# A change to a kernel

A Trainium2 kernel in Tile for eight cores. Each change is traced through the code before it is run; then its result is given, and at the end why.

## The inputs

From the reference program:

~~~python
D_MODEL = 2048
BATCH = 1
SEQ = 256
DEPTH = 2
N_A_LAYERS = max(1, DEPTH // 2)
N_B_LAYERS = DEPTH - N_A_LAYERS
D_SGU = D_MODEL
SGU_CHUNK = 128
SGU_GROUPS = 16
SGU_GROUP_DIM = D_SGU // SGU_GROUPS
HEAD_DIM = 128
N_HEADS = D_MODEL // HEAD_DIM
MOBA_BLOCK = 256
MOBA_TOPK = 3
Q_CHUNK = 8
D_FF = -(-8 * D_MODEL // (3 * 256)) * 256
EPS = 1e-6
kernel_name = "yoco_sgu_moba_hybrid"
_drawn_inputs = setup_float32
def setup_float32(seed: int = 0) -> dict:
    key = jax.random.key(0)
    ks = iter(jax.random.split(key, 32))
    f32 = jnp.float32
    nrm = lambda shape, scale: jax.random.normal(next(ks), shape, f32) * scale
    gain = lambda shape: 1.0 + 0.02 * jax.random.normal(next(ks), shape, f32)
    return {
        "x": jax.random.normal(next(ks), (BATCH, SEQ, D_MODEL), f32),
        "a_norm": gain((N_A_LAYERS, D_MODEL)),
        "a_w_in": nrm((N_A_LAYERS, D_MODEL, 2 * D_SGU), D_MODEL ** -0.5),
        "a_ln_g": gain((N_A_LAYERS, D_SGU)),
        "a_ln_b": nrm((N_A_LAYERS, D_SGU), 0.02),
        "a_w_s": nrm((N_A_LAYERS, SGU_GROUPS, SGU_CHUNK, SGU_CHUNK), SGU_CHUNK ** -0.5),
        "a_b_s": gain((N_A_LAYERS, SGU_GROUPS, SGU_CHUNK)),
        "a_w_out": nrm((N_A_LAYERS, D_SGU, D_MODEL), D_SGU ** -0.5),
        "kv_norm": gain((D_MODEL,)),
        "w_k": nrm((D_MODEL, D_MODEL), D_MODEL ** -0.5),
        "w_v": nrm((D_MODEL, D_MODEL), D_MODEL ** -0.5),
        "k_norm": gain((HEAD_DIM,)),
        "b_norm": gain((N_B_LAYERS, D_MODEL)),
        "b_w_q": nrm((N_B_LAYERS, D_MODEL, D_MODEL), D_MODEL ** -0.5),
        "b_q_norm": gain((N_B_LAYERS, HEAD_DIM)),
        "b_w_o": nrm((N_B_LAYERS, D_MODEL, D_MODEL), D_MODEL ** -0.5),
        "ffn_norm": gain((DEPTH, D_MODEL)),
        "ffn_w_gate": nrm((DEPTH, D_MODEL, D_FF), D_MODEL ** -0.5),
        "ffn_w_up": nrm((DEPTH, D_MODEL, D_FF), D_MODEL ** -0.5),
        "ffn_w_down": nrm((DEPTH, D_FF, D_MODEL), D_FF ** -0.5),
    }
def setup_float32(seed=0):
    import zlib
    import numpy as np
    out = dict(_drawn_inputs(seed))
    spreads = {}
    factors = {'a_norm': 3.049,
     'a_ln_g': 7.11,
     'a_ln_b': 6.998,
     'a_b_s': 4.636,
     'kv_norm': 8.0,
     'k_norm': 8.0,
     'b_norm': 8.0,
     'b_q_norm': 8.0,
     'ffn_norm': 3.37}
    for name, (base, spread) in spreads.items():
        noise = np.random.default_rng([zlib.crc32(name.encode()), seed]).standard_normal(out[name].shape)
        drawn = base * np.exp(spread * noise) if base else spread * noise
        out[name] = __import__('jax').numpy.asarray(drawn.astype(out[name].dtype))
    for name, factor in factors.items():
        out[name] = (out[name] * factor).astype(out[name].dtype)
    return out
def setup_inputs():
    return {k: jnp.asarray(v).astype(jnp.bfloat16) for k, v in setup_float32(0).items()}
~~~

## The kernel

This version passes the check below.

~~~python
from concourse import mybir, bass, masks
CORES = ("core_a", "core_b", "hbm")
EPS = 1e-6
def input_shard_spec():
    return {
        "a_ln_g": (None, CORES),
        "a_ln_b": (None, CORES),
        "a_w_s": (None, CORES, None, None),
        "a_b_s": (None, CORES, None),
        "a_w_out": (None, None, CORES),
        "w_k": (None, CORES),
        "w_v": (None, CORES),
        "b_w_q": (None, None, CORES),
        "b_w_o": (None, None, CORES),
        "ffn_norm": (None, CORES),
        "ffn_w_gate": (None, None, CORES),
        "ffn_w_up": (None, None, CORES),
    }
def kernel(tc, ins, outs):
    nc = tc.nc
    BF, F32, HF = mybir.dt.bfloat16, mybir.dt.float32, mybir.dt.float16
    A = mybir.ActivationFunctionType
    O = mybir.AluOpType
    X = mybir.AxisListType.X
    ET = mybir.EngineType
    CH = (0, 1)
    RSQ = 2048 ** -0.5
    import contextlib
    with contextlib.ExitStack() as es:
        wp = es.enter_context(tc.sbuf_pool(name="wp", bufs=1))
        sp = es.enter_context(tc.sbuf_pool(name="sp", bufs=2))
        mm = es.enter_context(tc.psum_pool(name="mm", bufs=4))
        tr = es.enter_context(tc.psum_pool(name="tr", bufs=2))
        st = es.enter_context(tc.psum_pool(name="st", bufs=2))
        es.enter_context(tc.manual_schedule(engines={ET.PE, ET.Activation, ET.DVE, ET.Pool, ET.SP}))
        win_t = wp.tile([128, 8192], BF, name="win")
        win = win_t[:].rearrange("p (k c) -> p k c", c=512)
        wout = wp.tile([128, 16, 256], BF, name="wout")
        gu = wp.tile([128, 16, 1408], BF, name="gu")
        dn = wp.tile([128, 12288], BF, name="dn")
        qh = wp.tile([128, 12288], BF, name="qh")
        wo = wout
        qkv = qh[:].rearrange("p (k c) -> p k c", c=768)
        x_t = wp.tile([128, 6144], BF, name="x_t")
        xn0 = wp.tile([128, 2048], BF, name="xn0")
        aa_t = wp.tile([128, 4096], BF, name="aa_t")
        hg = [x_t[:, 0:6144].rearrange("p (r i s) -> p r i s", r=8, i=6), qh[:, 0:6144].rearrange("p (r i s) -> p r i s", r=8, i=6)]
        dn0 = dn[:].rearrange("p (i c) -> p i c", c=2048)
        dn1 = dn[:].rearrange("p (r i c) -> p r i c", r=8, i=6)
        ag1 = [wp.tile([128, 8, 2, 128], BF, name=f"ag1_{c}") for c in CH]
        ag2 = [wp.tile([128, 8, 2, 128], BF, name=f"ag2_{c}") for c in CH]
        ag3 = [wp.tile([128, 8, 2, 128], BF, name=f"ag3_{c}") for c in CH]
        aa = [aa_t[:, c * 2048:(c + 1) * 2048].rearrange("p (j r f) -> p j r f", j=2, r=8) for c in CH]
        part_ = [win_t[:, 4096 + c * 2048:4096 + (c + 1) * 2048].rearrange("p (j r f) -> p j r f", j=2, r=8) for c in CH]
        wf = win_t[:, 0:4096].bitcast(F32)
        su_, gl_ = [wf[:, q * 768:(q + 1) * 768].rearrange("p (i s) -> p i s", i=6) for q in range(2)]
        pe_ = wf[:, 1536:2048].rearrange("p (h k) -> p h k", h=2)
        ga = [t[:].rearrange("p r i f -> p r (i f)") for t in ag3]
        bnr = [wp.tile([128, 8, 6], F32, name=f"bnr{c}") for c in CH]
        srow = [[wp.tile([8, 128], F32, name=f"srow{k}_{c}") for c in CH] for k in range(3)]
        ident = wp.tile([128, 128], BF, name="ident")
        idf = wp.tile([128, 128], F32, name="idf")
        ones = wp.tile([128, 128], BF, name="ones")
        onesf = wp.tile([128, 128], F32, name="onesf")
        tri = wp.tile([128, 128], F32, name="tri")
        cmask = wp.tile([128, 128], BF, name="cmask")
        masks.make_identity(nc, ident[:])
        warm = gu[:, 15, 0:512]
        nc.vector.memset(warm, 1.0)
        for _ in range(14):
            wps = st.tile([128, 512], F32, name="wps", tag="st")
            nc.tensor.matmul(wps[:], lhsT=warm[:, 0:128], rhs=warm, start=True, stop=True)
        nc.vector.memset(onesf[:], 1.0)
        nc.vector.memset(ones[:], 1.0)
        shared = [qh, x_t, *ag1, *ag2, *ag3, aa_t, *bnr, *srow[0], *srow[1], *srow[2]]
        NS = 40
        cc = es.enter_context(tc.collective(replica_groups=[list(range(8))], shared_outs=[t[:] for t in shared], sems=NS))
        sems = list(cc.sems)
        def bcast(dst, src, tens, pat="R p i s -> S p R i s", kind="repeat"):
            sem = sems.pop(0)
            inc = cc.remote_dma_broadcast_einops(dst, src, remote_sem=sem, **{kind: pat})
            cc.wait_inc(sem, inc, acquire=[dst])
        masks.make_identity(nc, idf[:])
        mh = wp.tile([128, 4], F32, name="mh")
        nc.vector.memset(mh[:], -0.5)
        def rsqrt(o, i, n=1):
            nc.gpsimd.tensor_tensor(o, i, mh[:, 0:n], O.pow)
        def bcast_row(r):
            d = sp.tile([128, 128], F32, name="dg", tag="w5", bufs=3)
            nc.vector.tensor_scalar(d[:], idf[:], r, None, O.mult)
            rp = st.tile([128, 512], F32, name="rp", tag="st")
            nc.tensor.matmul(rp[:, 0:128], lhsT=onesf[:], rhs=d[:], start=True, stop=True)
            return rp
        masks.make_causal_mask(nc, cmask[:], -1e30)
        nc.gpsimd.memset(tri[:], 1.0)
        nc.gpsimd.affine_select(out=tri[:], in_=tri[:], compare_op=O.is_ge, fill=0.0, base=0, pattern=[[1, 128]], channel_multiplier=-1)
        x = ins["x"][0]
        nc.scalar.preload_act_table(A.Gelu_apprx_tanh)
        xn = [xn0[:], x_t[:, 0:2048]]
        for h in range(2):
            nc.sync.dma_start(out=xn[0][:, h * 1024:(h + 1) * 1024], in_=x[0:128, h * 1024:(h + 1) * 1024])
        pid = nc.sync.partition_id()
        G = wp.tile([54, 128], BF, name="G")
        rowv = lambda a: a.rearrange("(r f) -> r f", f=128)
        nc.scalar.dma_start(out=G[0:16, :], in_=rowv(ins["a_norm"][0]))
        ws = wp.tile([128, 2, 128], BF, name="ws")
        lng = wp.tile([128, 256], BF, name="lng")
        lnb = wp.tile([128, 256], BF, name="lnb")
        bsr = wp.tile([1, 256], BF, name="bsr")
        def late_loads(part):
            if part == 0:
                nc.gpsimd.dma_start(out=ws[:], in_=ins["a_w_s"][0].rearrange("g t s -> t g s"))
                nc.gpsimd.dma_start(out=G[48:52, :], in_=ins["ffn_norm"].rearrange("l (r f) -> (l r) f", f=128))
                nc.gpsimd.dma_start(out=bsr[:], in_=ins["a_b_s"][0].flatten().unsqueeze(0))
                return
            nc.gpsimd.dma_start(out=lng[:], in_=ins["a_ln_g"][0].partition_broadcast(128))
            nc.gpsimd.dma_start(out=lnb[:], in_=ins["a_ln_b"][0].partition_broadcast(128))
            nc.gpsimd.dma_start(out=G[16:32, :], in_=rowv(ins["b_norm"][0]))
            nc.gpsimd.dma_start(out=G[32:48, :], in_=rowv(ins["kv_norm"]))
            nc.gpsimd.dma_start(out=G[52:53, :], in_=rowv(ins["k_norm"]))
            nc.gpsimd.dma_start(out=G[53:54, :], in_=rowv(ins["b_q_norm"][0]))
        kview = lambda a: a.rearrange("(k p) c -> p k c", p=128)
        xown = [wp.tile([128, 256], BF, name=f"xown{c}") for c in CH]
        def load_k(dst, src, step):
            for k in range(0, 16, step):
                nc.sync.dma_start(out=dst[:, k:k + step, :], in_=src[:, k:k + step, :])
        wi = kview(ins["a_w_in"][0])
        for k in range(0, 16, 4):
            if k == 12:
                nc.sync.dma_start(out=xn[1], in_=x[128:256, :])
            for h in range(2):
                nc.sync.dma_start(out=win[:, k:k + 4, h * 256:(h + 1) * 256],
                                  in_=wi[:, k:k + 4, bass.ds(pid * 256 + h * 2048, 256)])
        for c in CH:
            nc.sync.dma_start(out=xown[c][:], in_=x[c * 128:(c + 1) * 128, bass.ds(pid * 256, 256)])
        load_k(wout, kview(ins["a_w_out"][0]), 4)
        def load_gu(l):
            g, u = kview(ins["ffn_w_gate"][l]), kview(ins["ffn_w_up"][l])
            for (lo, hi), (ul, uh) in (((0, 256), (0, 320)), ((256, 704), (320, 704))):
                st_ = 4 if hi == 256 else 2
                for k in range(0, 16, st_):
                    nc.sync.dma_start(out=gu[:, k:k + st_, lo:hi], in_=g[:, k:k + st_, lo:hi])
                    nc.sync.dma_start(out=gu[:, k:k + st_, 704 + ul:704 + uh], in_=u[:, k:k + st_, ul:uh])
        load_gu(0)
        for i in range(5):
            nc.sync.dma_start(out=dn0[:, i, :], in_=ins["ffn_w_down"][0][bass.ds(pid * 704 + i * 128, 128), :])
        nc.sync.dma_start(out=dn0[0:64, 5, :], in_=ins["ffn_w_down"][0][bass.ds(pid * 704 + 640, 64), :])
        for j, w in enumerate((ins["b_w_q"][0], ins["w_k"], ins["w_v"])):
            wv = kview(w)
            for k in range(0, 16, 4):
                nc.sync.dma_start(out=qkv[:, k:k + 4, j * 256:(j + 1) * 256], in_=wv[:, k:k + 4, :])
        gT = wp.tile([128, 54], F32, name="gT")
        an, bn, kvn, fn, kg, qg = gT[:, 0:16], gT[:, 16:32], gT[:, 32:48], gT[:, 48:52], gT[:, 52:53], gT[:, 53:54]
        def gains(lo, hi):
            p = tr.tile([128, 1024], BF, name="gtp", tag="tr")
            nc.tensor.transpose(p[:, 0:hi], G[0:hi, :], ident[0:hi, 0:hi])
            nc.vector.tensor_copy(gT[:, lo:hi], p[:, lo:hi])
        xT, rsn, rsb, cmp_ = [None, None], [None, None], [None, None], [None, None]
        rr_ = [None, None]
        def stage0_ss(c):
            ss = sp.tile([128, 2], F32, name="ss")
            junk = ag3[c][:].rearrange("p r i s -> p (r i s)")
            nc.scalar.activation(junk[:, 0:1024], xn[c][:, 0:1024], A.Square, scale=RSQ, accum_out=ss[:, 0:1])
            nc.vector.scalar_tensor_tensor(junk[:, 1024:2048], xn[c][:, 1024:2048], 1.0 / 2048, xn[c][:, 1024:2048], O.mult, O.mult, accum_out=ss[:, 1:2])
            m = sp.tile([128, 1], F32, name="rm")
            nc.vector.scalar_tensor_tensor(m[:], ss[:, 0:1], EPS, ss[:, 1:2], O.add, O.add)
            r = sp.tile([128, 1], F32, name="rr")
            rsqrt(r[:], m[:])
            rr_[c] = r
        def stage0(c):
            r = rr_[c]
            if c == 0:
                gains(0, 16)
            db = sp.tile([128, 128], BF, name="db")
            nc.vector.tensor_scalar(db[:], ident[:], r[:], None, O.mult)
            xT[c] = x_t[:, 2048 + c * 2048:2048 + (c + 1) * 2048].bitcast(HF).rearrange("p (k s) -> p k s", k=16)
            for h in range(4):
                p = tr.tile([128, 4, 128], F32, name="xtp", tag="tr")
                for k in range(4):
                    nc.tensor.matmul(p[:, k, :], lhsT=xn[c][:, (h * 4 + k) * 128:(h * 4 + k + 1) * 128], rhs=db[:], start=True, stop=True)
                if h % 2 == 0:
                    nc.vector.tensor_tensor(xT[c][:, h * 4:h * 4 + 4, :], p[:],
                                            an[:, h * 4:h * 4 + 4].unsqueeze(2).to_broadcast([128, 4, 128]), O.mult)
                else:
                    for k in range(4):
                        nc.scalar.activation(xT[c][:, h * 4 + k, :], p[:, k, :], A.Copy, scale=an[:, h * 4 + k:h * 4 + k + 1])
            rb = sp.tile([128, 1], BF, name="rb")
            nc.vector.tensor_copy(rb[:], r[:])
            rf = sp.tile([128, 1], F32, name="rf")
            nc.vector.tensor_copy(rf[:], rb[:])
            nc.vector.reciprocal(rf[:], rf[:])
            rsn[c] = wp.tile([128, 1], F32, name=f"rsn{c}")
            nc.vector.tensor_tensor(rsn[c][:], rf[:], r[:], O.mult)
        def stage0b(c):
            rp = bcast_row(rsn[c][:])
            rsb[c] = wp.tile([128, 128], F32, name=f"rsb{c}")
            nc.vector.tensor_copy(rsb[c][:], rp[:, 0:128])
        uT, vv, xo = [None] * 2, [None] * 2, [None] * 2
        def stage1(c):
            up = mm.tile([128, 512], F32, name="up", tag="mm")
            vp = mm.tile([128, 512], F32, name="vp", tag="mm")
            for k in range(16):
                f = dict(start=k == 0, stop=k == 15)
                for m in range(2):
                    nc.tensor.matmul(up[:, m * 128:(m + 1) * 128], lhsT=win[:, k, m * 128:(m + 1) * 128], rhs=xT[c][:, k, :],
                                     start=k == 0 and m == 0, stop=k == 15 and m == 1)
                nc.tensor.matmul(vp[:, 0:256], lhsT=xT[c][:, k, :], rhs=win[:, k, 256:512], **f)
                if k == 4:
                    stage0b(c)
                if k == 10 and c == 0:
                    stage0_ss(1)
                if k % 4 == 3 and k < 15:
                    yield "pe", 1.05
            vv[c] = sp.tile([128, 256], F32, name=f"vv{c}", tag="vv")
            nc.scalar.activation(vv[c][:], vp[:, 0:256], A.Gelu_apprx_tanh, scale=rsn[c][:])
            bs = sp.tile([128, 6], F32, name="bs")
            nc.vector.bn_stats(bs[:], vv[c][:])
            bcast(bnr[c][:], bs[:], bnr[c], "R p f -> S p R f")
            ut = sp.tile([128, 256], F32, name="ut", tag="w1", bufs=2)
            nc.vector.tensor_tensor(ut[:].rearrange("p (m s) -> p m s", m=2), up[:, 0:256].rearrange("p (m s) -> p m s", m=2),
                                    rsb[c][:].unsqueeze(1).to_broadcast([128, 2, 128]), O.mult)
            uT[c] = sp.tile([128, 256], F32, name=f"uT{c}", tag="uT")
            nc.scalar.activation(uT[c][:], ut[:], A.Gelu_apprx_tanh)
            yield "pe", 1.05
            yield "lat", 3.7
            yield from stage_mix(c)
        xg = [None] * 2
        def make_xg(c, r, gain):
            xg[c] = sp.tile([128, 2, 128], F32, name=f"xg{c}", tag=f"xg{c}", bufs=1)
            for m in range(2):
                nc.vector.tensor_scalar(xg[c][:, m, :], r[:, m, :], gain[:, m:m + 1], None, O.mult)
        def own_x(c):
            p = tr.tile([128, 2, 128], BF, name="xop", tag="tr")
            for m in range(2):
                nc.tensor.transpose(p[:, m, :], xown[c][:, m * 128:(m + 1) * 128], ident[:])
            xo[c] = sp.tile([128, 2, 128], F32, name=f"xo{c}", tag=f"xr{c}")
            nc.vector.tensor_copy(xo[c][:], p[:])
            make_xg(c, xo[c], fn[:, 0:2])
        wT = wp.tile([128, 2, 128], BF, name="wT")
        def setup_ws():
            p = tr.tile([128, 2, 128], BF, name="wsp", tag="tr")
            for g in range(2):
                nc.tensor.transpose(p[:, g, :], ws[:, g, :], ident[:])
            nc.vector.tensor_tensor(wT[:], p[:], tri[:].unsqueeze(1).to_broadcast([128, 2, 128]), O.mult)
        def stage_mix(c):
            mp = mm.tile([128, 512], F32, name="mp", tag="mm")
            for g in range(2):
                nc.tensor.matmul(mp[:, g * 128:(g + 1) * 128], lhsT=ones[0:1, :], rhs=bsr[:, g * 128:(g + 1) * 128], start=g == 0, stop=False)
            ag = sp.tile([128, 2], F32, name="ag")
            nc.vector.bn_aggr(ag[:], bnr[c][:])
            rs = sp.tile([128, 1], F32, name="rs")
            nc.vector.tensor_scalar(ag[:, 1:2], ag[:, 1:2], EPS, None, O.add)
            rsqrt(rs[:], ag[:, 1:2])
            t = sp.tile([128, 256], F32, name="nt", tag="w1", bufs=2)
            nc.vector.scalar_tensor_tensor(t[:], vv[c][:], ag[:, 0:1], lng[:], O.subtract, O.mult)
            n = sp.tile([128, 256], HF, name="nn", tag="w3", bufs=3)
            nc.vector.scalar_tensor_tensor(n[:], t[:], rs[:], lnb[:], O.mult, O.add)
            yield "lat", 1.3
            for g in range(2):
                nc.tensor.matmul(mp[:, g * 128:(g + 1) * 128], lhsT=n[:, g * 128:(g + 1) * 128], rhs=wT[:, g, :], start=False, stop=g == 1)
            y = sp.tile([128, 2, 128], BF, name="y", tag="snd", bufs=4)
            nc.vector.tensor_tensor(y[:].rearrange("p g t -> p (g t)"), mp[:, 0:256], uT[c][:], O.mult)
            bcast(ag1[c][:], y[:], ag1[c])
            yield "pe", 0.2
        mb, rn = [None] * 2, [None] * 2
        def stats(c, r, srow_c, nat=False):
            yield "lat", 0.8
            sq = sp.tile([128, 2, 128], BF, name="sq", tag="w3", bufs=3)
            nc.scalar.activation(sq[:], r[:], A.Square, scale=RSQ)
            p = st.tile([128, 512], F32, name="sqp", tag="st")
            for m in range(2):
                nc.tensor.matmul(p[0:1, 0:128], lhsT=ones[:, 0:1], rhs=sq[:, m, :], start=m == 0, stop=m == 1)
            rr = sp.tile([1, 128], F32, name="srs")
            nc.vector.tensor_copy(rr[:], p[0:1, 0:128])
            bcast(srow_c[:], rr[:], srow_c, "R p f -> S (R p) f")
            yield "lat", 4.5
            p = st.tile([128, 512], F32, name="rsp", tag="st")
            nc.tensor.matmul(p[:, 0:1], lhsT=srow_c[:], rhs=onesf[0:8, 0:1], start=True, stop=True)
            m = sp.tile([128, 1], F32, name="rm")
            nc.vector.tensor_scalar(m[:], p[:, 0:1], EPS, None, O.add)
            rn[c] = sp.tile([128, 1], F32, name="rn")
            rsqrt(rn[c][:], m[:])
            if nat:
                mb[c] = sp.tile([128, 2], F32, name="mb")
                nc.vector.tensor_scalar(mb[c][:, 0:1], m[:], EPS, None, O.mult)
                nc.vector.tensor_tensor(mb[c][:, 1:2], m[:], rn[c][:], O.mult)
            yield "lat", 1.2
            rp = bcast_row(rn[c][:])
            rsb[c] = sp.tile([128, 128], F32, name="rsb_")
            nc.vector.tensor_copy(rsb[c][:], rp[:, 0:128])
            yield "pe", 0.3
            yield "set", ("rsb", c)
        xr = [None] * 2
        def stage_out(c, w, src, dst, gain, srow_c, name, res):
            p = mm.tile([128, 512], F32, name="op", tag="mm")
            s = sp.tile([128, 2, 128], BF, name="sx", tag="snd", bufs=4)
            for m in range(2):
                for k in range(16):
                    nc.tensor.matmul(p[:, m * 128:(m + 1) * 128], lhsT=w[:, k, m * 128:(m + 1) * 128],
                                     rhs=src[:, k // 2, k % 2, :], start=k == 0, stop=k == 15)
                nc.vector.scalar_tensor_tensor(s[:, m, :], p[:, m * 128:(m + 1) * 128], gain[:, m:m + 1], xg[c][:, m, :], O.mult, O.add)
                if m == 0:
                    yield "pe", 1.05
            bcast(dst[:], s[:], dst)
            r = sp.tile([128, 2, 128], F32, name=f"{name}{c}", tag=f"xr{c}")
            nc.vector.tensor_tensor(r[:], p[:, 0:256].rearrange("p (m s) -> p m s", m=2), res[:], O.add)
            xr[c] = r
            yield "pe", 1.05
            yield "clear", ("rsb", c)
            yield "spawn", stats(c, r, srow_c)
        hT = [None] * 2
        def stage_gu(c, src, srow_c, l):
            h = hT[c] = sp.tile([128, 6, 128], BF, name="hT")
            su = su_
            ga_ = gl_
            def evac(i, p):
                P = 128 if i < 5 else 64
                g = sp.tile([128, 128], F32, name="sc", tag="w5", bufs=3)
                nc.vector.tensor_tensor(g[0:P, :], p[0:P, 0:128], rsb[c][0:P, :], O.mult)
                t = sp.tile([128, 128], F32, name="tt")
                nc.scalar.activation(t[0:P, :], g[0:P, :], A.Tanh, scale=0.5)
                if i < 5:
                    nc.vector.tensor_tensor(su[64:128, i, :], p[0:64, 128:256], rsb[c][0:64, :], O.mult)
                    nc.vector.tensor_tensor(su[0:64, i + 1, :], p[64:128, 128:256], rsb[c][64:128, :], O.mult)
                else:
                    nc.vector.tensor_tensor(su[0:64, 0, :], p[64:128, 0:128], rsb[c][64:128, :], O.mult)
                nc.vector.scalar_tensor_tensor(ga_[0:P, i, :], t[0:P, :], 1.0, g[0:P, :], O.add, O.mult)
                if i > 0:
                    nc.vector.scalar_tensor_tensor(h[0:P, i, :], ga_[0:P, i, :], 0.5, su[0:P, i, :], O.mult, O.mult)
                if i == 5:
                    nc.vector.scalar_tensor_tensor(h[:, 0, :], ga_[:, 0, :], 0.5, su[:, 0, :], O.mult, O.mult)
                if l == 0 and not c:
                    pass
                if l == 1 and i in (2, 4):
                    bcast(hg[c][:, :, i - 1:i + 1, :], h[:, i - 1:i + 1, :], qh)
                if l == 1 and i == 5:
                    bcast(hg[c][:, :, 0, :], h[:, 0, :], qh, "R p s -> S p R s")
                    bcast(hg[c][0:64, :, 5, :], h[0:64, 5, :], qh, "R p s -> S p R s")
            todo = []
            for i in range(6):
                if l == 0 and c == 0:
                    yield "at", (0, 23.0, 26.0, 31.0, 33.0, 35.0)[i]
                p = mm.tile([128, 512], F32, name="gp", tag="mm")
                cols = (i * 128, 768 + i * 128) if i < 5 else (640,)
                for m, lo in enumerate(cols):
                    for k in range(16):
                        nc.tensor.matmul(p[:, m * 128:(m + 1) * 128], lhsT=gu[:, k, lo:lo + 128],
                                         rhs=src[:, k // 2, k % 2, :], start=k == 0, stop=k == 15)
                todo.append((i, p))
                if ("rsb", c) in flags:
                    for a in todo:
                        evac(*a)
                    todo = []
                elif i == 1:
                    yield "pe", 2.1
                    yield "wait", ("rsb", c)
                    for a in todo:
                        evac(*a)
                    todo = []
                    continue
                if l == 0:
                    scale_qkv()
                yield "pe", 2.1 if i < 5 else 1.05
            assert not todo
        def stage_down0(c):
            h = hT[c]
            part = part_[c]
            for j in range(2):
                for b in range(2):
                    p = mm.tile([128, 512], F32, name="dp", tag="mm")
                    for r in range(4):
                        m = 2 * (4 * b + r) + j
                        for i in (1, 2, 3, 4, 5, 0):
                            K = 128 if i < 5 else 64
                            nc.tensor.matmul(p[:, r * 128:(r + 1) * 128], lhsT=dn0[0:K, i, m * 128:(m + 1) * 128], rhs=h[0:K, i, :],
                                             start=i == 1, stop=i == 0)
                    dst = part[:, j, 4 * b:4 * b + 4, :].rearrange("p r s -> p (r s)")
                    if b == 0:
                        nc.scalar.activation(dst, p[:], A.Copy)
                    else:
                        nc.scalar.activation(dst[:, 0:256], p[:, 0:256], A.Copy)
                        nc.vector.tensor_copy(dst[:, 256:512], p[:, 256:512])
                    if b == 1:
                        bcast(aa[c][:, j, :, :], part[:, j, :, :], aa[c], "R p S f -> S p R f", "rearrange")
                    yield "pe", 1.6
        def stage_sum0(c, dst, srow_c):
            r = sp.tile([128, 2, 128], F32, name=f"x2_{c}", tag=f"xr{c}")
            s = sp.tile([128, 2, 128], BF, name="sx", tag="snd", bufs=4)
            for j in range(2):
                red = sp.tile([128, 128], F32, name="red", tag="w5", bufs=3)
                nc.vector.tensor_reduce(red[:], aa[c][:, j, :, :].rearrange("p r s -> p s r"), X, O.add)
                nc.vector.tensor_tensor(s[:, j, :], red[:], xr[c][:, j, :], O.add)
                nc.vector.tensor_tensor(r[:, j, :], red[:], xr[c][:, j, :], O.add)
                if j == 0:
                    yield "lat", 1.6
            bcast(dst[:], s[:], dst)
            xr[c] = r
            make_xg(c, r, fn[:, 2:4])
            yield "clear", ("rsb", c)
            yield "spawn", stats(c, r, srow_c, True)
        kT = wp.tile([128, 2, 256], HF, name="kT")
        vN = wp.tile([128, 2, 256], BF, name="vN")
        qT, rq = [None] * 2, [None] * 2
        QKG = wp.tile([128, 1], F32, name="QKG")
        sk = [0]
        def scale_qkv():
            if sk[0] == 0:
                nc.vector.tensor_scalar(QKG[:], qg, kg, 128 ** -0.5, O.mult, O.mult)
            for k in (sk[0], sk[0] + 1):
                if k < 16:
                    nc.vector.tensor_scalar(qkv[:, k, 0:256], qkv[:, k, 0:256], bn[:, k:k + 1], None, O.mult)
                    nc.vector.tensor_scalar(qkv[:, k, 256:768], qkv[:, k, 256:768], kvn[:, k:k + 1], None, O.mult)
            sk[0] += 2
        def stage_qkv(c, src):
            p = mm.tile([128, 4, 128], F32, name="qp", tag="mm")
            for m in range(4):
                for k in range(16):
                    nc.tensor.matmul(p[:, m, :], lhsT=qkv[:, k, m * 128:(m + 1) * 128], rhs=src[:, k // 2, k % 2, :], start=k == 0, stop=k == 15)
                if m < 3:
                    yield "pe", 1.05
            sq = sp.tile([128, 4, 128], BF, name="qsq", bufs=1)
            nc.scalar.activation(sq[:], p[:], A.Square, scale=128 ** -0.5)
            yield "pe", 1.05
            pv = mm.tile([128, 512], F32, name="pv", tag="mm")
            for k in range(16):
                nc.tensor.matmul(pv[:, 0:256], lhsT=src[:, k // 2, k % 2, :], rhs=qkv[:, k, 512:768], start=k == 0, stop=k == 15)
                if k == 7:
                    yield "pe", 1.05
            yield "pe", 1.05
            p2 = st.tile([128, 512], F32, name="qp2", tag="st")
            for m in range(4):
                nc.tensor.matmul(p2[:, m:m + 1], lhsT=sq[:, m, :], rhs=ones[:, 0:1], start=True, stop=True)
            yield "wait", ("rsb", c)
            t = sp.tile([128, 4], F32, name="qt", bufs=1)
            nc.vector.tensor_scalar(t[:], p2[:, 0:4], mb[c][:, 0:1], None, O.add)
            rq[c] = sp.tile([128, 4], F32, name="rq")
            rsqrt(rq[c][:], t[:], 4)
            ks = sp.tile([128, 2, 128], F32, name="ks", bufs=1)
            nc.scalar.activation(ks[:], p[:, 2:4, :], A.Copy, scale=QKG[:])
            qT[c] = sp.tile([128, 2, 128], HF, name="qT")
            nc.vector.tensor_tensor(qT[c][:], p[:, 0:2, :], rsb[c][:].unsqueeze(1).to_broadcast([128, 2, 128]), O.mult)
            nc.scalar.activation(vN[:, c, :], pv[:, 0:256], A.Copy, scale=rn[c][:])
            dk = sp.tile([128, 2, 128], F32, name="dk", bufs=1)
            for h in range(2):
                nc.vector.tensor_scalar(dk[:, h, :], idf[:], rq[c][:, 2 + h:3 + h], None, O.mult)
            nc.vector.tensor_scalar(rq[c][:, 0:2], rq[c][:, 0:2], mb[c][:, 1:2], None, O.mult)
            yield "lat", 1.5
            kb = st.tile([128, 512], F32, name="kb", tag="st")
            nc.tensor.matmul(kb[:, 0:256], lhsT=onesf[:], rhs=dk[:], start=True, stop=True)
            nc.vector.tensor_tensor(kT[:, :, c * 128:(c + 1) * 128], kb[:, 0:256].rearrange("p (h s) -> p h s", h=2), ks[:], O.mult)
            yield "pe", 0.5
            yield "set", ("kT", c)
            yield "lat", 0.6
        def stage_attn(c):
            nk = c + 1
            s = tr.tile([128, 2, nk * 128], F32, name="sp", tag="tr")
            for h in range(2):
                for k in range(nk):
                    d = k == c
                    nc.tensor.matmul(s[:, h, k * 128:(k + 1) * 128], lhsT=qT[c][:, h, :], rhs=kT[:, h, k * 128:(k + 1) * 128], start=True, stop=not d)
                    if d:
                        nc.tensor.matmul(s[:, h, k * 128:(k + 1) * 128], lhsT=ident[:], rhs=cmask[:], start=False, stop=True)
            nm = sp.tile([128, 2], F32, name="nm")
            nc.vector.tensor_reduce(nm[:], s[:], X, O.max, negate=True)
            nc.vector.tensor_tensor(nm[:], nm[:], rq[c][:, 0:2], O.mult)
            pe = pe_
            rs = sp.tile([128, 2], F32, name="rsum")
            for h in range(2):
                nc.scalar.activation(pe[:, h, 0:nk * 128], s[:, h, :], A.Exp, bias=nm[:, h:h + 1], scale=rq[c][:, h:h + 1], accum_out=rs[:, h:h + 1])
            ri = sp.tile([128, 2], F32, name="ri")
            nc.vector.reciprocal(ri[:], rs[:])
            pb = sp.tile([128, 2, 256], BF, name="pb", bufs=1)
            for h in range(2):
                nc.vector.tensor_scalar(pb[:, h, 0:nk * 128], pe[:, h, 0:nk * 128], ri[:, h:h + 1], None, O.mult)
            yield "lat", 2.2
            pp = tr.tile([128, 2, nk, 128], BF, name="pp", tag="tr")
            for h in range(2):
                for k in range(nk):
                    nc.tensor.transpose(pp[:, h, k, :], pb[:, h, k * 128:(k + 1) * 128], ident[:])
            pT = sp.tile([128, 2, nk, 128], BF, name=f"pT{c}", bufs=1)
            nc.vector.tensor_copy(pT[:], pp[:])
            yield "lat", 0.6
            o = tr.tile([128, 512], F32, name="ov", tag="tr")
            for h in range(2):
                for k in range(nk):
                    nc.tensor.matmul(o[:, h * 128:(h + 1) * 128], lhsT=vN[:, k, h * 128:(h + 1) * 128], rhs=pT[:, h, k, :], start=k == 0, stop=k == nk - 1)
            ob = sp.tile([128, 2, 128], BF, name="ob", tag="snd", bufs=4)
            nc.vector.tensor_copy(ob[:].rearrange("p g t -> p (g t)"), o[:, 0:256])
            bcast(ag1[c][:], ob[:], ag1[c])
            yield "pe", 0.3
        x3n = [None] * 2
        def x3nat(c, r):
            p = tr.tile([128, 512], F32, name="x3p", tag="tr")
            for m in range(2):
                nc.tensor.transpose(p[:, m * 128:(m + 1) * 128], r[:, m, :], idf[:])
            x3n[c] = sp.tile([128, 256], F32, name=f"x3n{c}", tag="vv")
            nc.scalar.activation(x3n[c][:], p[:, 0:256], A.Copy)
        def stage_down1(c):
            p = mm.tile([128, 512], F32, name="fp", tag="mm")
            for i in (1, 2, 3, 4, 0, 5):
                K = 128 if i < 5 else 64
                for r in range(8):
                    nc.tensor.matmul(p[:, 0:256], lhsT=hg[c][0:K, r, i, :], rhs=dn1[0:K, r, i, :], start=i == 1 and r == 0, stop=i == 5 and r == 7)
                yield "pe", 1.05
            f = sp.tile([128, 256], BF, name="fin", tag="snd", bufs=4)
            nc.vector.tensor_tensor(f[:], p[:, 0:256], x3n[c][:], O.add)
            bcast(ga[c], f[:], ga[c], "R p f -> S p R f")
            nc.sync.dma_start(out=outs[0][0][c * 128:(c + 1) * 128, :], in_=ga[c].rearrange("p r f -> p (r f)"))
        flags = set()
        def weave(threads):
            now, live = 0.0, []
            for pr, g in enumerate(threads):
                live.append([0.0, pr, g, None])
            while live:
                ok = [t for t in live if t[3] is None or t[3] in flags]
                assert ok, "weave: every thread waits"
                rdy = [t for t in ok if t[0] <= now + 0.15]
                if not rdy:
                    now = min(t[0] for t in ok)
                    continue
                t = min(rdy, key=lambda t: t[1])
                t[3] = None
                try:
                    what, v = next(t[2])
                except StopIteration:
                    live.remove(t)
                    continue
                if what == "pe":
                    now += v
                    t[0] = now
                elif what == "lat":
                    t[0] = now + v
                elif what == "at":
                    t[0] = max(now, v)
                elif what == "set":
                    flags.add(v)
                elif what == "clear":
                    flags.discard(v)
                elif what == "wait":
                    t[3] = v
                elif what == "spawn":
                    live.append([now, t[1] - 10, v, None])
        LAG = 3.3
        def chain(c):
            if c == 0:
                yield "at", 6.5
            yield from stage1(c)
            if c == 0:
                yield "set", "s1"
            yield "lat", LAG
            if c == 1:
                nc.scalar.preload_act_table(A.Tanh)
            yield from stage_out(c, wout, ag1[c], ag2[c], fn[:, 0:2], srow[0][c], "x1_", xo[c])
            if c == 1:
                load_k(wo, kview(ins["b_w_o"][0]), 4)
            yield "lat", LAG
            yield from stage_gu(c, ag2[c], srow[0][c], 0)
            yield "set", ("gu0", c)
            if c == 1:
                load_gu(1)
            yield "lat", 1.0
            yield "at", 45.0
            yield from stage_down0(c)
            if c == 1:
                dd = ins["ffn_w_down"][1]
                for r in range(8):
                    nc.sync.dma_start(out=dn1[:, r, 0:5, :], in_=dd[r * 704:r * 704 + 640, bass.ds(pid * 256, 256)].rearrange("(i p) c -> p i c", p=128))
                    nc.sync.dma_start(out=dn1[0:64, r, 5, :], in_=dd[r * 704 + 640:r * 704 + 704, bass.ds(pid * 256, 256)])
            yield "lat", 1.8
            yield from stage_sum0(c, ag3[c], srow[1][c])
            yield "lat", LAG
            yield from stage_qkv(c, ag3[c])
            yield "wait", ("kT", 0)
            yield from stage_attn(c)
            yield "lat", LAG
            yield from stage_out(c, wo, ag1[c], ag2[c], fn[:, 2:4], srow[2][c], "x3_", xr[c])
            yield "lat", LAG
            yield from stage_gu(c, ag2[c], srow[2][c], 1)
            x3nat(c, xr[c])
            yield "lat", LAG
            yield from stage_down1(c)
        late_loads(0)
        stage0_ss(0)
        late_loads(1)
        stage0(0)
        def chainB():
            yield "at", 10.7
            stage0(1)
            yield "pe", 1.2
            yield from chain(1)
        def side():
            yield "at", 12.0
            gains(16, 54)
            setup_ws()
            own_x(0)
            own_x(1)
            yield "pe", 0.4
        weave([chain(0), chainB(), side()])
~~~

## The check

Each version is built for the chip and then run in the instruction-level simulator with its race detector on. The run must end, and the outputs must be finite and agree with the reference within bounds. A version can fail by a data race, a semaphore race, a deadlock, NaN or inf, wrong values, a read of memory that it has not written, or a refusal by the build. The simulator fills memory that was never written with NaN and refuses most reads of bytes that still belong to an earlier tile. Tile gives a tile its slot at its first write; tiles of one tag take their slots in the order in which the code first writes them, while other ready work may be reordered; a deadlock over slots is found when the kernel is built.

## Change 1, to the kernel above

~~~diff
--- before.py
+++ after.py
@@ -121,34 +121,42 @@
             nc.gpsimd.dma_start(out=G[53:54, :], in_=rowv(ins["b_q_norm"][0]))
         kview = lambda a: a.rearrange("(k p) c -> p k c", p=128)
         xown = [wp.tile([128, 256], BF, name=f"xown{c}") for c in CH]
+        wlist = []
+        def wd(o, i):
+            d = nc.sync.dma_start(out=o, in_=i)
+            if len(wlist) >= 4:
+                tc.add_manual_dep(d.ins, wlist[-4].ins.name,
+                                  mybir.DependencyInfo(mybir.DependencyClass.Sync, mybir.DependencyReason.DATA), reason="weight queue depth")
+            wlist.append(d)
         def load_k(dst, src, step):
             for k in range(0, 16, step):
-                nc.sync.dma_start(out=dst[:, k:k + step, :], in_=src[:, k:k + step, :])
+                wd(dst[:, k:k + step, :], src[:, k:k + step, :])
         wi = kview(ins["a_w_in"][0])
         for k in range(0, 16, 4):
             if k == 12:
-                nc.sync.dma_start(out=xn[1], in_=x[128:256, :])
-            for h in range(2):
-                nc.sync.dma_start(out=win[:, k:k + 4, h * 256:(h + 1) * 256],
-                                  in_=wi[:, k:k + 4, bass.ds(pid * 256 + h * 2048, 256)])
+                wd(xn[1], x[128:256, :])
+            for h in range(2):
+                wd(win[:, k:k + 4, h * 256:(h + 1) * 256],
+                                  wi[:, k:k + 4, bass.ds(pid * 256 + h * 2048, 256)])
         for c in CH:
-            nc.sync.dma_start(out=xown[c][:], in_=x[c * 128:(c + 1) * 128, bass.ds(pid * 256, 256)])
+            wd(xown[c][:], x[c * 128:(c + 1) * 128, bass.ds(pid * 256, 256)])
         load_k(wout, kview(ins["a_w_out"][0]), 4)
         def load_gu(l):
             g, u = kview(ins["ffn_w_gate"][l]), kview(ins["ffn_w_up"][l])
             for (lo, hi), (ul, uh) in (((0, 256), (0, 320)), ((256, 704), (320, 704))):
                 st_ = 4 if hi == 256 else 2
                 for k in range(0, 16, st_):
-                    nc.sync.dma_start(out=gu[:, k:k + st_, lo:hi], in_=g[:, k:k + st_, lo:hi])
-                    nc.sync.dma_start(out=gu[:, k:k + st_, 704 + ul:704 + uh], in_=u[:, k:k + st_, ul:uh])
+                    wd(gu[:, k:k + st_, lo:hi], g[:, k:k + st_, lo:hi])
+                    wd(gu[:, k:k + st_, 704 + ul:704 + uh], u[:, k:k + st_, ul:uh])
         load_gu(0)
-        for i in range(5):
-            nc.sync.dma_start(out=dn0[:, i, :], in_=ins["ffn_w_down"][0][bass.ds(pid * 704 + i * 128, 128), :])
-        nc.sync.dma_start(out=dn0[0:64, 5, :], in_=ins["ffn_w_down"][0][bass.ds(pid * 704 + 640, 64), :])
+        for i in range(6):
+            n = 128 if i < 5 else 64
+            for h in range(2):
+                wd(dn0[0:n, i, h * 1024:(h + 1) * 1024], ins["ffn_w_down"][0][bass.ds(pid * 704 + i * 128, n), h * 1024:(h + 1) * 1024])
         for j, w in enumerate((ins["b_w_q"][0], ins["w_k"], ins["w_v"])):
             wv = kview(w)
             for k in range(0, 16, 4):
-                nc.sync.dma_start(out=qkv[:, k:k + 4, j * 256:(j + 1) * 256], in_=wv[:, k:k + 4, :])
+                wd(qkv[:, k:k + 4, j * 256:(j + 1) * 256], wv[:, k:k + 4, :])
         gT = wp.tile([128, 54], F32, name="gT")
         an, bn, kvn, fn, kg, qg = gT[:, 0:16], gT[:, 16:32], gT[:, 32:48], gT[:, 48:52], gT[:, 52:53], gT[:, 53:54]
         def gains(lo, hi):
@@ -292,18 +300,21 @@
             yield "set", ("rsb", c)
         xr = [None] * 2
         def stage_out(c, w, src, dst, gain, srow_c, name, res):
-            p = mm.tile([128, 512], F32, name="op", tag="mm")
+            pm = []
             s = sp.tile([128, 2, 128], BF, name="sx", tag="snd", bufs=4)
             for m in range(2):
+                p = mm.tile([128, 512], F32, name="op", tag="mm")
+                pm.append(p)
                 for k in range(16):
-                    nc.tensor.matmul(p[:, m * 128:(m + 1) * 128], lhsT=w[:, k, m * 128:(m + 1) * 128],
+                    nc.tensor.matmul(p[:, 0:128], lhsT=w[:, k, m * 128:(m + 1) * 128],
                                      rhs=src[:, k // 2, k % 2, :], start=k == 0, stop=k == 15)
-                nc.vector.scalar_tensor_tensor(s[:, m, :], p[:, m * 128:(m + 1) * 128], gain[:, m:m + 1], xg[c][:, m, :], O.mult, O.add)
+                nc.vector.scalar_tensor_tensor(s[:, m, :], p[:, 0:128], gain[:, m:m + 1], xg[c][:, m, :], O.mult, O.add)
                 if m == 0:
                     yield "pe", 1.05
             bcast(dst[:], s[:], dst)
             r = sp.tile([128, 2, 128], F32, name=f"{name}{c}", tag=f"xr{c}")
-            nc.vector.tensor_tensor(r[:], p[:, 0:256].rearrange("p (m s) -> p m s", m=2), res[:], O.add)
+            for m in range(2):
+                nc.vector.tensor_tensor(r[:, m, :], pm[m][:, 0:128], res[:, m, :], O.add)
             xr[c] = r
             yield "pe", 1.05
             yield "clear", ("rsb", c)
@@ -358,8 +369,6 @@
                         evac(*a)
                     todo = []
                     continue
-                if l == 0:
-                    scale_qkv()
                 yield "pe", 2.1 if i < 5 else 1.05
             assert not todo
         def stage_down0(c):
@@ -406,12 +415,14 @@
         def scale_qkv():
             if sk[0] == 0:
                 nc.vector.tensor_scalar(QKG[:], qg, kg, 128 ** -0.5, O.mult, O.mult)
-            for k in (sk[0], sk[0] + 1):
+            for k in range(sk[0], sk[0] + 2):
                 if k < 16:
                     nc.vector.tensor_scalar(qkv[:, k, 0:256], qkv[:, k, 0:256], bn[:, k:k + 1], None, O.mult)
-                    nc.vector.tensor_scalar(qkv[:, k, 256:768], qkv[:, k, 256:768], kvn[:, k:k + 1], None, O.mult)
+                    nc.vector.tensor_scalar(qkv[:, k, 256:512], qkv[:, k, 256:512], kvn[:, k:k + 1], None, O.mult)
+                    nc.scalar.activation(qkv[:, k, 512:768], qkv[:, k, 512:768], A.Copy, scale=kvn[:, k:k + 1])
             sk[0] += 2
         def stage_qkv(c, src):
+            yield "wait", "scaled"
             p = mm.tile([128, 4, 128], F32, name="qp", tag="mm")
             for m in range(4):
                 for k in range(16):
@@ -564,8 +575,8 @@
             if c == 1:
                 dd = ins["ffn_w_down"][1]
                 for r in range(8):
-                    nc.sync.dma_start(out=dn1[:, r, 0:5, :], in_=dd[r * 704:r * 704 + 640, bass.ds(pid * 256, 256)].rearrange("(i p) c -> p i c", p=128))
-                    nc.sync.dma_start(out=dn1[0:64, r, 5, :], in_=dd[r * 704 + 640:r * 704 + 704, bass.ds(pid * 256, 256)])
+                    wd(dn1[:, r, 0:5, :], dd[r * 704:r * 704 + 640, bass.ds(pid * 256, 256)].rearrange("(i p) c -> p i c", p=128))
+                    wd(dn1[0:64, r, 5, :], dd[r * 704 + 640:r * 704 + 704, bass.ds(pid * 256, 256)])
             yield "lat", 1.8
             yield from stage_sum0(c, ag3[c], srow[1][c])
             yield "lat", LAG
@@ -595,4 +606,10 @@
             own_x(0)
             own_x(1)
             yield "pe", 0.4
-        weave([chain(0), chainB(), side()])
+        def scaler():
+            yield "at", 49.0
+            for _ in range(8):
+                scale_qkv()
+                yield "lat", 0.9
+            yield "set", "scaled"
+        weave([chain(0), chainB(), side(), scaler()])
~~~

### Trace

1. The diff, hunk by hunk.
- `wd` and `wlist`: every weight load on the SP queue gains a Sync edge to the load four places earlier. `xn[1]`, `win`, `xown`, `wout` and `gu` go through it.
- `dn0`: six loads become twelve, each of half the columns. `qkv` loads go through `wd`.
- `stage_out`: one `op` tile becomes two (tag `mm`), and `r` is written per `m`.
- `stage_gu`: the `scale_qkv()` call is removed.
- `scale_qkv`: the v columns 512:768 move to ScalarE. `stage_qkv` first yields `"wait", "scaled"`.
- `dn1` loads go through `wd`.
- New thread `scaler`, started at 49.0, sets `"scaled"`.

2. `wd` by hand. Loads 0 to 3 find `len(wlist)` at 0 to 3 and add no edge. Load 4 sees length 4, so `wlist[-4]` is load 0; load 5 gets load 1. The append follows the lookup, so a load never names itself. Every edge points to a load issued earlier on the same queue. Can that close a cycle? The wait sits on SP, and load n-4 needs no later SP instruction to finish. At the phase boundaries, the first `wo` load names a late `qkv` load, the first layer-1 `gu` load names the first of the four `wo` loads, and the first `dn1` load names a layer-1 `gu` load. Each target waits only for work traced before it. The Trainium skill's DMA page says completion is not FIFO per issuing engine, and the edge does not rely on that order: it asks for a completion wait. No cycle follows.

3. Do the loads still carry the same bytes? `xn[1]` is still loaded at `k == 12` into `x_t[:, 0:2048]`. For `dn0`, i=0..4 has n=128 with h=0 giving columns 0:1024 and h=1 giving 1024:2048. For i=5, n=64 starts at `pid * 704 + 640`, into partitions 0:64. `stage_down0` reads `dn0[0:K, i, ...]` with K=64 at i=5, so partitions 64:128 of that row stay unread. The coverage equals the old one.

4. `stage_out` and the four `mm` slots. Tile 0 is held across the `"pe", 1.05` yield and until `r` is written, which is two tiles for one chain. Could both chains together need a fifth tile while four await later readers? Held across yields: `stage1` two (`up`, `vp`), `stage_mix` one, after both were read; `stage_gu` at most two in `todo` (i=0, 1) before the wait on `rsb`; `stage_qkv` two (`qp`, `pv`); `stage_down0` none, `stage_down1` one; `stage_out` one, and two live at once from m=1 until `r` is written. Only `chain(0)` and `chain(1)` use the tag: `side` uses `tr`, `stats` uses `st`, and `scaler` uses no PSUM. The maximum is 2 + 2 = 4, for example chain 0 in `todo` and chain 1 in `stage_out`. A chain asking for its second tile faces at most three held, so the slots suffice exactly.

5. Operands of the new PSUM code. Each `op` is [128, 512] fp32, one 2 KiB bank; the matmuls write 0:128 with `start` at k=0 and `stop` at k=15. The m=1 group is now in another bank, so its `start` cannot clear m=0's bits, and DVE reading tile 0 does not meet PE writing tile 1's bank. `r[:, m, :]` takes `pm[m][:, 0:128]` from PSUM and `res[:, m, :]` from SBUF: one PSUM input, as the PSUM page requires. Both halves of `r` are written before `xr[c] = r`.

6. Does the broadcast of `s` still order reuse of `ag1` across cores? `bcast(dst[:], s[:], dst)` follows both writes of `s`, and the m=1 write needs the last matmul reading `src`. A peer that has received `ag2` therefore knows those reads ended. The ordering is kept.

7. Scaling count: `scaler` runs eight trips with `sk[0]` = 0, 2, ..., 14. Trip 1 covers k=0, 1 and writes `QKG`; trip 4 covers k=6, 7; trip 8 covers k=14, 15. All 16 slices are scaled once, and no other caller is left. The columns are 0:256 by `bn`, 256:512 and 512:768 by `kvn`: the full 768. `bn`, `kvn`, `qg` and `kg` come from `gains(16, 54)` in `side` at 12.0, traced before 49.0.

8. Could `stage_qkv` be traced before the scaling ends? The wait comes before its first tile and matmul, and `"scaled"` is set after trip 8 and never cleared. Can `weave` then assert? The scaler uses only `"at"` and `"lat"` until it sets the flag, so it stays in `ok`. It has the lowest priority: chains in `stage_down0` can push it past 49, to roughly 58, and it finishes near 65. The chains then simply wait, holding no `mm` tile.

9. That wait may align the two chains at `stage_qkv`, where `qsq`, `qt`, `ks` and `dk` have one buffer. Could chain 1 allocate one while chain 0's has readers to come? A `"pe"` yield leaves chain 0 ready at `now`, and `min` by priority picks it again, so it reaches the `p2` matmuls before chain 1 starts. If chain 0 then rests at `"lat", 1.5` with `ks` and `dk` live, chain 1 needs about six time units of matmuls before its own `ks`; chain 0 returns first. Those slots free in time.

10. The ScalarE copy in place: bf16 SBUF to the same bytes, with `kvn[:, k:k+1]` as a [128, 1] fp32 scale, a legal ACTIVATE. DVE writes disjoint columns. The `pv` matmul reads 512:768 of the same tile afterwards, a tracked dependency. Is a peer's write of `hg[1]` into `qh` ordered after this new access? That write needs the peer's `ag2[1]` from every core, hence this core's `ag1[1]` from `stage_attn(1)`, hence `vN` and the `pv` matmuls that consume the scaled columns. The chain covers it.

11. Weighing: the riskiest change is the second `op` tile, and the count of two per chain against `bufs=4` closes it. The next is the moved scaling, closed by the `"scaled"` wait before `stage_qkv`. The manual edges all point backwards; the exact builder handling of a `Sync` edge is not printed. The arithmetic is unchanged apart from the engine of one scaling. The forecast is that the version passes.

Verdict before the run: it passes the check (chance of passing: 84 in 100).

### Result

The version passed the check.

## Why change 1 passed

A near version read memory that it had not written, or went out of bounds:

~~~text
concourse.bass_interp.WorkerFailure: Worker process crashed during simulation: 1 (exit code 1), 2 (exit code 1), 3 (exit code 1), 4 (exit code 1), 5 (exit code 1), 6 (exit code 1), 7 (exit code 1), 8 (exit code 1)
Worker 1 raised RuntimeError: Attempt to read data for sbuf tensor QKG_269 (id: 46) accessed memory that's uninitialized
(The other workers' errors are in this exception's `raised`, and on stderr.)
~~~

From that version to this one:

~~~diff
--- before.py
+++ after.py
@@ -392,6 +392,4 @@
                     if b == 1:
                         bcast(aa[c][:, j, :, :], part[:, j, :, :], aa[c], "R p S f -> S p R f", "rearrange")
-                    if c == 1:
-                        scale_qkv()
                     yield "pe", 1.6
         def stage_sum0(c, dst, srow_c):
@@ -418,11 +416,12 @@
             if sk[0] == 0:
                 nc.vector.tensor_scalar(QKG[:], qg, kg, 128 ** -0.5, O.mult, O.mult)
-            for k in range(sk[0], sk[0] + 4):
+            for k in range(sk[0], sk[0] + 2):
                 if k < 16:
                     nc.vector.tensor_scalar(qkv[:, k, 0:256], qkv[:, k, 0:256], bn[:, k:k + 1], None, O.mult)
                     nc.vector.tensor_scalar(qkv[:, k, 256:512], qkv[:, k, 256:512], kvn[:, k:k + 1], None, O.mult)
                     nc.scalar.activation(qkv[:, k, 512:768], qkv[:, k, 512:768], A.Copy, scale=kvn[:, k:k + 1])
-            sk[0] += 4
+            sk[0] += 2
         def stage_qkv(c, src):
+            yield "wait", "scaled"
             p = mm.tile([128, 4, 128], F32, name="qp", tag="mm")
             for m in range(4):
@@ -608,3 +607,9 @@
             own_x(1)
             yield "pe", 0.4
-        weave([chain(0), chainB(), side()])
+        def scaler():
+            yield "at", 49.0
+            for _ in range(8):
+                scale_qkv()
+                yield "lat", 0.9
+            yield "set", "scaled"
+        weave([chain(0), chainB(), side(), scaler()])
~~~

The easiest place to break was the order in which the threads are traced. `QKG` has one writer, the first `scale_qkv()` call, and one reader, `scale=QKG[:]` in the `ks` activation of `stage_qkv`. Dependencies follow the traced order, so a read traced before its writer has nothing to wait for.

In the near version `scale_qkv()` ran only under `if c == 1:` in `stage_down0`, four slices per call. Nothing made chain 0 wait for chain 1, and `weave` favours chain 0. Its `stage_qkv(0)` was therefore traced, up to and past the `ks` read, before chain 1's first call, and the message names `QKG_269` as uninitialized. That read is the only one of `QKG`; the exact trip times are not printed. The same order would also leave chain 0's matmuls on unscaled `qkv` (not run separately).

Here `yield "wait", "scaled"` opens `stage_qkv`, and `scaler` sets the flag only after eight calls of two slices, k=0 to 15. So the write of `QKG` and all scaling are traced before either chain's reads. The deciding rule comes from the code and the message. In the version before change 1, `scale_qkv()` ran inside `stage_gu` when `l == 0`, so chain 0's own calls preceded its `stage_qkv`.

With the doubled `op` tiles a chain needs at most two `mm` slots, at most four in all, which `bufs=4` covers.

On a chip. No chip run of this version is shown, and a pass in the simulator leaves that open.

The trace in hindsight. Step 8 decided it, with step 7: the flag is set after all eight trips and both chains wait for it before any read. Step 4 closes the slot risk with two tiles per chain against four. Step 8's times, "roughly 58" and "near 65", are false: followed through `weave` with the printed yields, `scaler` makes its first call near 61, held back by chain 0's `stage_down0` and then chain 1's `stage_gu`, and it sets the flag near 75. The argument does not need them, because both chains wait for the flag whenever it comes. Step 11 left open the builder's handling of a `Sync` manual edge; the pass settles that it builds and runs here.

To carry over. When a producer moves into another thread of a hand-woven trace, check that every consumer's read is traced after the last producing call, as a wait on a flag set after that call ensures, since tracing order alone decides whether the read has a writer.
